# A change to a kernel

A Trainium2 kernel in raw Bass. Each change is traced through the code before it is run; then its result is given, and at the end why.

## The inputs

From the reference program:

~~~python
D_MODEL = 2048
BATCH = 1
SEQ = 256
DEPTH = 1
ATTN_HEADS = 8
HEAD_DIM = 128
ATTN_WIDTH = ATTN_HEADS * HEAD_DIM
CONV_WIDTH = D_MODEL // 2
CONV_K = 3
MOBA_BLOCK = 256
MOBA_TOP_K = 3
QUERY_CHUNK = 64
D_FF = 4 * D_MODEL
PLE_DIM = 256
RMS_EPS = 1e-6
IN_SIZES = (ATTN_WIDTH, ATTN_WIDTH, ATTN_WIDTH, CONV_WIDTH, CONV_WIDTH, CONV_WIDTH, D_MODEL, D_MODEL)
IN_COLS = sum(IN_SIZES)
N_MIXERS = 2
N_META = 16
CONV_WIDTH_2 = 31
HEAD_DIM_2 = 64
N_HEADS = D_MODEL // HEAD_DIM_2
N_KV_HEADS = N_HEADS // 8
GROUP = N_HEADS // N_KV_HEADS
WINDOW = 128
BLOCK = 128
N_BUCKETS = 32
MAX_DISTANCE = 128
D_FF_2 = ((8 * D_MODEL + 3 * 256 - 1) // (3 * 256)) * 256
QKV_WIDTH = (N_HEADS + 2 * N_KV_HEADS) * HEAD_DIM_2
LN_EPS = 1e-5
NEG_INF = -1e30
_drawn_inputs = setup_inputs
def setup_inputs(seed=0):
    out = dict(first_inputs(seed))
    for name, value in second_inputs(seed + 1).items():
        if name != "x":
            out[name + "_2"] = value
    return out
def setup_inputs(seed=0):
    import zlib
    import numpy as np
    out = dict(_drawn_inputs(seed))
    spreads = {}
    factors = {'g_q': 8.0,
     'g_k': 8.0,
     'g_ple': 8.0,
     'conv_b_in_2': 4.461,
     'conv_b_dw_2': 2.784,
     'conv_ln_g_2': 4.317,
     'conv_ln_b_2': 4.998,
     'conv_b_out_2': 3.063,
     'norm_mix_pre_2': 4.579,
     'norm_mix_post_2': 5.173,
     'norm_ffn_pre_2': 4.368,
     'norm_ffn_post_2': 6.367}
    for name, (base, spread) in spreads.items():
        noise = np.random.default_rng([zlib.crc32(name.encode()), seed]).standard_normal(out[name].shape)
        drawn = base * np.exp(spread * noise) if base else spread * noise
        out[name] = jnp.asarray(drawn.astype(out[name].dtype))
    for name, factor in factors.items():
        out[name] = (out[name] * factor).astype(out[name].dtype)
    return out
~~~

## The kernel

This version passes the check below. Parts that the changes do not touch are left out, as marked.

~~~python
from contextlib import ExitStack
import concourse.bass as bass
from concourse import mybir
F32 = mybir.dt.float32
F32R = mybir.dt.float32r
ALU = mybir.AluOpType
ACT = mybir.ActivationFunctionType
AX_X = mybir.AxisListType.X
ds = bass.ds
P = 128
D = 2048
T = 256
KT = D // P
# ... lines 14 to 18 left out
META = 16
TM = T + META
TAPS2 = 31
FF2 = 5632
RMS_EPS, LN_EPS = 1e-6, 1e-5
SCALE = HD ** -0.5
NEG = -1e30
RING = 4
UNIT = 1024
# ... lines 28 to 36 stand in the diff
def plan():
    sizes = [("qkv", 12, 4), ("ga", 8, 4), ("ccx", 8, 4), ("cb", 4, 4), ("gc", 8, 4), ("attn_out", 8, 2),
             ("conv_out", 8, 2), ("w_o", 8, 4), ("ple", 8, 0.5)]
    for r in range(4):
        sizes += [(f"up{r}", 8, 4), (f"down{r}", 8, 4)]
    sizes += [("gate", 8, 4), ("conv2", 16, 4), ("out2", 8, 4)]
    for r, pairs in enumerate((8, 8, 6)):
        sizes += [(f"glu{r}", 2 * pairs, 4), (f"back{r}", 8, pairs // 2)]
    at, hp, unit = {}, 0, 0
    for name, n, per in sizes:
        at[name] = (hp, unit)
# ... lines 48 to 50 left out
def two_block_kernel(nc, io, out):
    at, _, UNITS = plan()
    with ExitStack() as ctx:
        def sb(name, shape, dt=F32, where=ctx):
            return where.enter_context(nc.sbuf_tensor(name, shape, dt))
        def sem(name):
            return ctx.enter_context(nc.semaphore(name))
        r = sb("r", [P, KT, T])
        A = sb("A", [P, KT, 2 * TM], F32R)
# ... lines 60 to 63 left out
        work = sb("work", [P, 12804])
        cross = sb("cross", [P, 2, T])
        s = sb("s", [P, 2, 2, TM])
        sq = sb("sq", [P, 2 * T])
        acc = sb("acc", [P, 2 * T])
        var = sb("var", [P, 2 * T])
        root = sb("root", [P, 2 * T])
        rstd = sb("rstd", [P, TM])
        ident = sb("ident", [P, P])
        ones_r = sb("ones_r", [P, P], F32R)
        three = sb("three", [P, 1])
        gv = sb("gv", [P, 2, P])
        taps2 = sb("taps2", [P, KT, TAPS2])
        small = sb("small", [P, 4, 2])
        with ExitStack() as early:
            mask = sb("mask", [P, 3 * P], F32, early)
            S = sb("S", [P, 3 * P], F32, early)
            PT = sb("PT", [P, 3 * P], F32, early)
            vt = sb("vt", [P, 2 * P], F32, early)
# ... lines 83 to 94 stand in the diff
        def area(a, n, w):
            return work[:, a:a + n * w].rearrange("p (n w) -> p n w", n=n)
        qkv = work[:, 0:24 * T].rearrange("p (a h t) -> p a h t", a=3, h=HEADS)
        qkv_flat = area(0, 24, T)
        GA = area(24 * T, KT, T)
        cr = area(40 * T, CT, T)
        cin = area(48 * T, 2, T + 2)
        GC = area(0, KT, T)
# ... lines 103 to 105 left out
        V1, V2 = work[:, 40 * T:40 * T + P], work[:, 40 * T + P:40 * T + 2 * P]
        taps_raw = work[0:TAPS2, 4096:4096 + D]
        meta_raw = work[0:META, 16 * T:16 * T + D]
        p_raw = work[:, 40 * T:42 * T].rearrange("p (a d) -> p a d", a=2)
        metaT = work[:, 42 * T:43 * T].rearrange("p (k t) -> p k t", t=META)
        meta_sq = work[:, 43 * T:44 * T].rearrange("p (k t) -> p k t", t=META)
        meta_acc = work[:, 44 * T:44 * T + META]
        cin2 = area(0, KT, LEN2)
# ... lines 114 to 122 stand in the diff
        tok = small
        vec = {}
        for row, name in enumerate(["g_mix", "g_mlp", "g_ple"]):
            vec[name] = (0, 16 * row)
        vec["b_in"], vec["b_dw"], vec["ln_g"], vec["ln_b"] = (0, 48), (0, 80), (0, 96), (0, 112)
        for row, name in enumerate(["b_out", "mix_pre", "mix_post", "ffn_pre", "ffn_post"]):
            vec[name] = (1, 16 * row)
        vec["g_q"], vec["g_k"], vec["w_conv"] = (1, 80), (1, 81), (1, 82)
        def col(name, i):
            half, c = vec[name]
            return gv[:, half, ds(c + i, 1)]
        loaded = [sem(f"loaded{i}") for i in range(RING)]
        hi_ready, lo_ready, unit_used = sem("hi_ready"), sem("lo_ready"), sem("unit_used")
        cross_out, evacuated = sem("cross_out"), sem("evacuated")
# ... lines 137 to 144 left out
        newton, rstd_ready = sem("newton"), sem("rstd_ready")
# ... lines 146 to 156 left out
        late_turned, late_hi, p_ready, ple_half = sem("late_turned"), sem("late_hi"), sem("p_ready"), sem("ple_half")
        meta_step, meta_sum, meta_var, meta_act = sem("meta_step"), sem("meta_sum"), sem("meta_var"), sem("meta_act")
        meta_acc_ready = sem("meta_acc_ready")
        meta_hi, meta_ready = sem("meta_hi"), sem("meta_ready")
# ... lines 161 to 167 stand in the diff
        corrected = sem("corrected")
        mean_ready, centred, ln_normed, ln_silu, ln_hi, ln_ready = (sem("mean_ready"), sem("centred"), sem("ln_normed"),
                                                                    sem("ln_silu"), sem("ln_hi"), sem("ln_ready"))
# ... lines 171 to 185 left out
        def _(sp):
            def load(n, slot, src, first=False):
                if not first:
                    sp.wait_ge(lo_ready, n - RING + 1)
                dst = stage[:, slot, :].rearrange("p (k n) -> p k n", k=src.shape[1])
                sp.dma_start(dst, src).then_inc(loaded[slot], 16)
# ... lines 192 to 262 left out
        def _(pe):
            def step(hp, j, n0, M, kt0=0, units=4, slot0=0, ready=None, after=None, meta=False):
                for u in range(units):
# ... lines 266 to 269 left out
                    for k in range(4):
# ... lines 271 to 273 left out
                        first, last = u == 0 and k == 0, u == units - 1 and k == 3
                        for m in range(2):
# ... lines 276 to 278 left out
                            if meta:
# ... lines 280 to 282 left out
                                done = nc.tensor.matmul(o, lo, M[:, kt, 0:TM], start=False, stop=last)
                            else:
                                nc.tensor.matmul(bank.rearrange("p (a t) -> p a t", a=2), hi, both_parts(M, kt),
                                                 start=first, stop=False)
                                done = nc.tensor.matmul(bank[:, T:2 * T], lo, M[:, kt, 0:T], start=False, stop=last)
# ... lines 288 to 296 left out
            def column_sums(k, last=0):
                pe.wait_ge(acc_ready, 9 * (k + 1))
                nc.tensor.matmul(xp[:, 0, 0:T], ones, acc[:, 0:T], start=True, stop=False)
                done = nc.tensor.matmul(xp[:, 0, 0:T], ones, acc[:, T:2 * T], start=False, stop=not last)
                if last:
                    pe.wait_ge(last_sq, last)
                    nc.tensor.matmul(xp[:, 0, 0:T], ones, root[:, 0:T], start=False, stop=False)
                    done = nc.tensor.matmul(xp[:, 0, 0:T], ones, root[:, T:2 * T], start=False, stop=True)
                done.then_inc(stat_ready, 1)
            pe.wait_ge(consts, 4)
            for c in range(4):
# ... lines 308 to 311 left out
                for kk in range(4):
                    for t in range(2):
                        kt = 4 * c + kk
                        o = (kk % 2) * T + t * P
                        done = nc.tensor.transpose(gp[:, 2 * j + kk // 2, o:o + P], xt[:, t, kt * P:kt * P + P], ident[:])
# ... lines 317 to 320 left out
            def past(h):
                return not isinstance(h, int) or h >= 1
            def norms(h):
                def f():
                    pe.wait_ge(qk_sq, 3 * h + 3)
                    if past(h):
                        pe.wait_ge(qk_var, h)
                    nc.tensor.matmul(xp[:, 0, :], ones_r[:], sq_parts[:, 0, :], start=True, stop=False)
                    nc.tensor.matmul(xp[:, 0, :], ones_r[:], sq_parts[:, 1, :], start=False, stop=True).then_inc(qk_sum, 1)
                return f
            def scores(h):
                def f():
                    pe.wait_ge(qk_hat, 2 * h + 2)
                    if past(h):
                        pe.wait_ge(masked, h)
                    nc.tensor.matmul(xp[:, 1, 0:P], qk[:, 0, 0:P], qk[:, 1, 0:P], start=True, stop=True)
                    nc.tensor.matmul(xp[:, 1, P:3 * P], qk[:, 0, P:T], qk[:, 1, :], start=True, stop=True).then_inc(scored, 1)
                return f
            def turn(h):
                def f():
                    pe.wait_ge(probs, 2 * h + 2)
                    pe.wait_ge(vh_ready, h + 1)
                    if past(h):
                        pe.wait_ge(pt_copied, 2 * h)
                    for c in range(3):
                        nc.tensor.transpose(xp[:, 2, c * P:c * P + P], S[:, c * P:c * P + P], ident[:])
                    nc.tensor.transpose(xp[:, 3, 0:P], vh[:, 0:P], ident[:])
                    nc.tensor.transpose(xp[:, 3, P:2 * P], vh[:, P:2 * P], ident[:]).then_inc(turned, 1)
                return f
            def output(h):
                def f():
                    pe.wait_ge(pt_copied, 2 * h + 2)
                    if past(h):
                        pe.wait_ge(attn_ready, h)
                    nc.tensor.matmul(xp[:, 3, T:2 * T], vt[:, 0:P], PT[:, 0:2 * P], start=True, stop=False)
                    nc.tensor.matmul(xp[:, 3, T + P:2 * T], vt[:, P:2 * P], PT[:, 2 * P:3 * P], start=False,
                                     stop=True).then_inc(pv_done, 1)
# ... lines 358 to 368 left out
            for k in range(KT):
                done = nc.tensor.transpose(xp[:, 3, k * TAPS2:(k + 1) * TAPS2], taps_raw[:, k * P:k * P + P],
# ... lines 371 to 394 left out
            for k in range(KT):
                done = nc.tensor.transpose(xp[:, 2, k * META:(k + 1) * META], meta_raw[:, k * P:k * P + P],
                                           ident[0:META, 0:META])
            done.then_inc(late_turned, 1)
# ... lines 399 to 401 left out
            nc.tensor.matmul(xp[:, 1, 0:META], ones, meta_acc, start=True, stop=True).then_inc(meta_sum, 1)
            pe.wait_ge(p_ready, 1)
            hp0, n0 = at["ple"]
            for u in range(4):
                pe.wait_ge(lo_ready, n0 + u + 1)
                for j in range(2):
                    pe.wait_ge(evacuated, XSLOTS + hp0 + 2 * u + j - 1)
                    for k in range(2):
                        for m in range(2):
# ... lines 411 to 413 left out
                            done = nc.tensor.matmul(gp[:, 2 * j + m, T:2 * T], wlo[:, u, c:c + P], pT[:, k, 0:T],
                                                    start=False, stop=(k == 1))
                    done.then_inc([ple_half, unit_used][j], 1)
            column_sums(1)
            with pe.Fori(0, 4) as rnd:
                for phase, M, ready in (("up0", B, (r_ready, 0, 4)), ("down0", A, (hidden_ready, 8 * rnd, 2))):
                    hp0, n0 = at[phase]
                    with pe.Fori(0, 4) as it:
                        for j in range(2):
                            step(hp0 + 16 * rnd + 2 * it + j, j, n0 + 64 * rnd + 8 * it + 4 * j, M, ready=ready)
# ... lines 424 to 426 left out
            pe.wait_ge(meta_ready, 1)
            def conv2(it, after=None):
                hp0, n0 = at["conv2"]
# ... lines 430 to 461 stand in the diff
                    done = nc.tensor.matmul(xp[:, 0, 0:T], ones, V[:, 2 * h + m, :], start=(h + m == 0), stop=(h + m == 7))
                return done
            pe.wait_ge(var_ready, 4)
# ... lines 465 to 469 left out
            def sums_of_squares(h):
                pe.wait_ge(ln_sq, h + 1)
                for m in range(2):
                    done = nc.tensor.matmul(xp[:, 1, 0:T], ones, [acc, root][h % 2][:, m * T:m * T + T],
# ... lines 474 to 478 left out
            for m in range(2):
                done = nc.tensor.matmul(xp[:, 0, T:2 * T], ones, V[:, KT - 2 + m, :], start=(m == 0), stop=(m == 1))
            done.then_inc(last_sum, 1)
# ... lines 482 to 496 left out
            def turn_r(t):
                for kt in range(KT):
                    done = nc.tensor.transpose(xp[:, kt // 4, (kt % 4) * P:(kt % 4) * P + P], r[:, kt, t * P:t * P + P], ident[:])
                done.then_inc(r_turned, 1)
# ... lines 501 to 508 left out
            def turn_f(t, c, kt_end):
                for kt in range(4 * c, kt_end):
                    k = kt % 4
                    done = nc.tensor.transpose((gp if t else xp)[:, c, k * P:k * P + P], F[:, kt, t * P:t * P + P], ident[:])
# ... lines 513 to 515 left out
            for c in range(3):
                done = turn_f(1, c, 4 * c + 4)
            pe.wait_ge(acc_ready, 9 * 7)
            for part_of in range(2):
# ... lines 520 to 522 left out
                for t in range(2):
                    for m in range(2):
                        done = nc.tensor.matmul(gp[:, 3, 2 * t + part_of:2 * t + part_of + 1], src[:, m * T + t * P:m * T + t * P + P],
# ... lines 526 to 535 left out
        def _(act):
# ... lines 537 to 545 left out
            def take_cross(hp, j, units_done, waited=None, bias=None):
# ... lines 547 to 550 left out
                else:
                    for m in range(2):
                        last = nc.scalar.activation(cross[:, m, :], gp[:, 2 * j + m, T:2 * T], ACT.Identity, bias=bias(m))
# ... lines 554 to 567 left out
            def root_of(k):
                act.wait_ge(inverse_ready, k + 1)
                nc.scalar.activation(root[:, 0:T], root[:, 0:T], ACT.Sqrt).then_inc(root_ready, 1)
            def apply_gain(src, gain, k, h, done):
# ... lines 572 to 575 left out
                for m in range(2):
                    t = src[:, ds(2 * h + m, 1), :]
                    last = nc.scalar.activation(t, t, ACT.Copy, scale=col(gain, 2 * h + m))
# ... lines 579 to 606 left out
            def past(h):
                return not isinstance(h, int) or h >= 1
# ... lines 609 to 643 left out
                def f(it, j):
                    if j == 0:
                        root_of(k)
                    tail(it, j)
# ... lines 648 to 652 left out
            nc.scalar.activation(taps2[:].rearrange("p k t -> p (k t)"), xp[:, 3, 0:KT * TAPS2], ACT.Copy).then_inc(vec_ready, 1)
# ... lines 654 to 662 left out
            def cb_tail(it, j):
                hp = 2 * it + j
                act.wait_ge(cb_mul, hp + 1)
                nc.scalar.activation(B[:, ds(CT + 2 * hp, 2), 0:T], s[:, j, :, 0:T], ACT.Copy).then_inc(cb_hi, 1)
            body("cb", 0, cb_tail, beside(8))
            body("cb", 1, cb_tail)
            def gc_tail(it, j):
                o = GC[:, ds(4 * it + 2 * j, 2), :]
                act.wait_ge(gc_ready, 2 * it + j + 1)
                nc.scalar.activation(o, o, ACT.Sigmoid).then_inc(gc_sig, 1)
            with act.Fori(0, 4) as it:
                body("gc", it, gc_tail)
            def attn_out_tail(hp, j):
                act.wait_ge(ga_ready, 8)
                nc.scalar.activation(GA[:, ds(2 * hp, 2), :], GA[:, ds(2 * hp, 2), :], ACT.Sigmoid).then_inc(ga_sig, 1)
            def conv_out_tail(hp, j):
                for back in (1, 0) if j == 3 else (1,) if j else ():
                    act.wait_ge(merged, hp - back + 1)
                    nc.scalar.activation(part(A, 0, 2 * (hp - back), 2), s[:, (j - back) % 2, :, 0:T],
                                         ACT.Copy).then_inc(merged_hi, 1)
            for phase, tail in (("attn_out", attn_out_tail), ("conv_out", conv_out_tail)):
                hp0, n0 = at[phase]
                with act.Fori(0, 2) as it:
                    for j in range(4):
                        n = n0 + 8 * it + 2 * j
                        convert(n, n0 // RING + 2 * it, 2, 2 * j)
                        take_cross(hp0 + 4 * it + j, j % 2, n + 2)
                        tail(4 * it + j, j)
# ... lines 691 to 700 stand in the diff
                    hi_of_r(0, B, "g_mlp", 2 * it + j)
            with act.Fori(0, 3) as it:
                body("w_o", it, w_o_tail)
            body("w_o", 3, w_o_tail)
            hp0, n0 = at["ple"]
# ... lines 706 to 713 left out
            nc.scalar.activation(root[:, T:TM], var[:, T:TM], ACT.Ln).then_inc(meta_act, 1)
            act.wait_ge(meta_act, 1)
            nc.scalar.activation(root[:, T:TM], root[:, T:TM], ACT.Exp, scale=-0.5).then_inc(meta_act, 1)
            def ffn1(rnd, last):
                hp0, n0 = at["up0"]
                with act.Fori(0, 4) as it:
                    for j in range(2):
# ... lines 721 to 724 left out
                        nc.scalar.activation(part(A, 0, 4 * it + 2 * j, 2), s[:, j, :, 0:T], ACT.Copy).then_inc(up_hi, 1)
                hp0, n0 = at["down0"]
                with act.Fori(0, 4) as it:
                    for j in range(2):
                        n = n0 + 64 * rnd + 8 * it + 4 * j
                        convert(n, n0 // RING + 16 * rnd + 2 * it + j)
                        take_cross(hp0 + 16 * rnd + 2 * it + j, j, n + 4)
                        if last:
                            hi_of_r(32, B, "g_ple", 2 * it + j)
            with act.Fori(0, 3) as rnd:
                ffn1(rnd, False)
            ffn1(3, True)
            def gate_tail(it, j):
# ... lines 738 to 784 stand in the diff
            for h in range(8):
                if h < 7:
                    act.wait_ge(centred, h + 1)
# ... lines 788 to 791 left out
                nc.scalar.activation([acc, root][h % 2][:].rearrange("p (m t) -> p m t", m=2), V[:, 2 * h:2 * h + 2, :],
                                     ACT.Square).then_inc(ln_sq, 1)
            root_of(4)
            for c in range(8):
                act.wait_ge(ln_normed, c + 1)
                for kt in (2 * c, 2 * c + 1):
                    nc.scalar.activation(V[:, kt, :], V[:, kt, :], ACT.Silu, scale=col("ln_g", kt),
                                         bias=col("ln_b", kt)).then_inc(ln_silu, 1)
                act.wait_ge(ln_silu, 2 * c + 2)
                nc.scalar.activation(part(B, 0, 2 * c, 2), V[:, 2 * c:2 * c + 2, :], ACT.Copy).then_inc(ln_hi, 1)
# ... lines 802 to 812 left out
            act.wait_ge(evacuated, XSLOTS + hp0 + 8)
# ... lines 814 to 843 left out
            def copy_r(t):
                act.wait_ge(r_turned, t + 1)
                nc.scalar.activation(rt[:, t, :], xp[:].rearrange("p b f -> p (b f)"), ACT.Copy).then_inc(rt_copied, 1)
# ... lines 847 to 866 left out
        def _(dve):
            def take_lo(n, slot):
                dve.wait_ge(hi_ready, n + 1)
                nc.vector.tensor_tensor(wlo[:, slot, :], stage[:, slot, :], whi[:, slot, :].bitcast(F32),
                                        ALU.subtract).then_inc(lo_ready, 1)
            def convert(n0, units=4, slot0=0):
                for u in range(units):
                    if not isinstance(n0, int) or n0 + u + RING < UNITS:
                        take_lo(n0 + u + RING, (slot0 + u) % RING)
            def add_up(hp, j, dst):
                dve.wait_ge(cross_out, hp + 1 - no_cross[0])
                nc.vector.tensor_tensor(dst, gp[:, 2 * j:2 * j + 2, 0:T], cross[:], ALU.add).then_inc(evacuated, 1)
# ... lines 879 to 885 stand in the diff
                    for u in range(4):
                        take_lo(n0 + 8 * it + 4 * j + RING + u, u)
                        if units and 4 * j + u in units:
# ... lines 889 to 891 left out
            def variance(k, n, eps, bank=0, plus=None):
                dve.wait_ge(stat_ready, n + 1)
                if plus is None:
                    nc.vector.tensor_scalar(var[:, 0:T], xp[:, bank, 0:T], 4.0 / D, 4.0 * eps, ALU.mult, ALU.add).then_inc(var_ready, 1)
                else:
                    nc.vector.scalar_tensor_tensor(var[:, 0:T], xp[:, bank, 0:T], 4.0 / D, plus, ALU.mult, ALU.add).then_inc(var_ready, 1)
# ... lines 898 to 915 stand in the diff
                for kt in range(4 * c, 4 * c + 4):
                    dve.wait_ge(x_hi, kt + 1)
                    nc.vector.scalar_tensor_tensor(A[:, kt, TM:TM + T], r[:, kt, :], col("g_mix", kt),
                                                   A[:, kt, 0:T].bitcast(F32), ALU.mult, ALU.subtract).then_inc(h1_ready, 1)
                take_lo(c, c)
            def normed_into(dst, ready, first=None):
                def tail(hp, it, j):
                    d = dst(it, j)
# ... lines 924 to 928 left out
            def past(h):
                return not isinstance(h, int) or h >= 1
            def norms(h):
                def variances():
# ... lines 933 to 935 left out
                    nc.vector.tensor_scalar(var[:], xp[:, 0, :], 4.0 / HD, 4.0 * RMS_EPS, ALU.mult, ALU.add).then_inc(qk_var, 1)
                return variances
            def hat(h):
                def hats():
# ... lines 940 to 942 left out
                    for i, g in enumerate(("g_q", "g_k")):
                        nc.vector.scalar_tensor_tensor(qk[:, i:i + 1, :], qkv[:, i, ds(h, 1), :], col(g, 0),
                                                       root[:, i * T:(i + 1) * T].unsqueeze(1), ALU.mult, ALU.mult).then_inc(qk_hat, 1)
                return hats
            def scores(h):
                def maxima():
# ... lines 949 to 951 left out
                    nc.vector.tensor_tensor(S[:], xp[:, 1, 0:3 * P], mask[:], ALU.add).then_inc(masked, 1)
# ... lines 953 to 988 left out
            def ccx_tail(hp, it, j):
# ... lines 990 to 992 left out
                four = s[:].rearrange("p j m t -> p (j m) t")[:, :, 0:T]
# ... lines 994 to 1065 left out
            nc.vector.tensor_reduce(meta_acc, meta_sq.rearrange("p k t -> p t k"), AX_X, ALU.add).then_inc(meta_acc_ready, 1)
# ... lines 1067 to 1078 left out
            nc.vector.tensor_scalar(var[:, T:TM], xp[:, 1, 0:META], 4.0 / D, 4.0 * RMS_EPS, ALU.mult, ALU.add).then_inc(meta_var, 1)
            def ffn1(rnd, last):
                hp0, n0 = at["up0"]
                with dve.Fori(0, 4) as it:
                    for j in range(2):
# ... lines 1084 to 1091 left out
                        nc.vector.tensor_tensor(part(A, 1, 4 * it + 2 * j, 2), t, part(A, 0, 4 * it + 2 * j, 2).bitcast(F32),
                                                ALU.subtract).then_inc(hidden_ready, 1)
# ... lines 1094 to 1101 left out
            def gate_tail(hp, it, j):
                h, t, rr = 2 * it + j, s[:, j, :, 0:T], r[:, ds(4 * it + 2 * j, 2), :]
                add_up(hp, j, t)
                nc.vector.tensor_tensor(t, t, by_rstd(), ALU.mult).then_inc(gate_normed, 1)
                dve.wait_ge(gate_sig, h + 1)
# ... lines 1107 to 1157 stand in the diff
            mean, square = sq[:, 0:T], sq[:, T:2 * T]
            nc.vector.tensor_scalar(mean, xp[:, 0, T:2 * T], 1.0 / D, None, ALU.mult).then_inc(mean_ready, 1)
            dve.wait_ge(mean_ready, 1)
            nc.vector.scalar_tensor_tensor(square, mean, -4.0, mean, ALU.mult, ALU.mult).then_inc(mean_ready, 1)
            dve.wait_ge(mean_ready, 2)
            nc.vector.tensor_scalar(square, square, 4.0 * LN_EPS, None, ALU.add).then_inc(corrected, 1)
            dve.wait_ge(corrected, 1)
            variance(4, 5, LN_EPS, bank=1, plus=square)
            for c in range(8 + 3):
# ... lines 1167 to 1170 left out
                if c >= 3:
                    h = c - 3
                    dve.wait_ge(ln_hi, h + 1)
                    nc.vector.tensor_tensor(part(B, 1, 2 * h, 2), V[:, 2 * h:2 * h + 2, :], part(B, 0, 2 * h, 2).bitcast(F32),
                                            ALU.subtract).then_inc(ln_ready, 1)
            dve.wait_ge(lo_ready, at["out2"][1] + RING)
# ... lines 1177 to 1189 left out
            def glu(rnd, it, hp_done=0, units=None):
                def tail(hp, it, j):
# ... lines 1192 to 1197 left out
                    four = s[:].rearrange("p j m t -> p (j m) t")[:, :, 0:T]
# ... lines 1199 to 1257 left out
        def _(pool):
# ... lines 1259 to 1268 left out
            for c in (0, 2):
                last = nc.gpsimd.affine_select(out=mask[:, c * P:c * P + P], in_=mask[:, c * P:c * P + P],
# ... lines 1271 to 1290 left out
            def squares(h):
# ... lines 1292 to 1295 left out
                nc.gpsimd.tensor_tensor(two(sq), x, x, ALU.mult).then_inc(qk_sq, 1)
                nc.gpsimd.tensor_tensor(two(sq_parts[:, 0, :]), x, x, ALU.mult).then_inc(qk_sq, 1)
                pool.wait_ge(qk_sq, 3 * h + 2)
                nc.gpsimd.tensor_tensor(sq_parts[:, 1, :], sq[:], sq_parts[:, 0, :].bitcast(F32), ALU.subtract).then_inc(qk_sq, 1)
                pool.wait_ge(qk_sq, 3 * h + 3)
            def refine(h):
                pool.wait_ge(qk_root, h + 1)
                nc.gpsimd.tensor_tensor(sq[:], root[:], root[:], ALU.mult).then_inc(qk_newton, 1)
                pool.wait_ge(qk_newton, 3 * h + 1)
                nc.gpsimd.tensor_tensor(sq[:], sq[:], var[:], ALU.mult).then_inc(qk_newton, 1)
                pool.wait_ge(qk_newton, 3 * h + 2)
                nc.gpsimd.tensor_tensor(sq[:], three[:].broadcast_to([P, 2 * T]), sq[:], ALU.subtract).then_inc(qk_newton, 1)
                pool.wait_ge(qk_newton, 3 * h + 3)
                nc.gpsimd.tensor_tensor(root[:], root[:], sq[:], ALU.mult).then_inc(qk_rstd, 1)
                pool.wait_ge(qk_rstd, h + 1)
            def values(h):
# ... lines 1312 to 1314 left out
                nc.gpsimd.tensor_copy(vh[:].unsqueeze(1), qkv[:, 2, ds(h, 1), :]).then_inc(vh_ready, 1)
# ... lines 1316 to 1325 left out
            def squares_of_r(k, c0, nsq):
                clear(k)
                with pool.Fori(0, 8) as h:
                    pool.wait_ge(r_updated, c0 + h + 1)
                    add_squares(k, h, r[:, ds(2 * h, 2), :], nsq)
# ... lines 1331 to 1337 stand in the diff
            pool.wait_ge(meta_step, 2)
            nc.gpsimd.tensor_tensor(mt, mt, mv, ALU.mult).then_inc(meta_step, 1)
            pool.wait_ge(meta_step, 3)
            nc.gpsimd.tensor_tensor(mt, three[:].broadcast_to([P, META]), mt, ALU.subtract).then_inc(meta_step, 1)
            pool.wait_ge(meta_step, 4)
            nc.gpsimd.tensor_tensor(my, my, mt, ALU.mult)
            half, c = vec["mix_pre"]
            nc.gpsimd.tensor_tensor(metaT, metaT, gv[:, half, c:c + KT].unsqueeze(2).broadcast_to([P, KT, META]),
                                    ALU.mult).then_inc(meta_step, 1)
            pool.wait_ge(meta_step, 5)
# ... lines 1348 to 1354 stand in the diff
            def take_lo(n, slot):
# ... lines 1356 to 1383 stand in the diff
                nc.gpsimd.tensor_tensor(v, v, var[:, T:2 * T].unsqueeze(1).broadcast_to([P, 2, T]), ALU.subtract).then_inc(centred, 1)
            pool.wait_ge(mean_ready, 1)
            for h in range(8):
                v = V[:, 2 * h:2 * h + 2, :]
                pool.wait_ge(ln_sq, h + 1)
                nc.gpsimd.tensor_tensor(v, v, sq[:, 0:T].unsqueeze(1).broadcast_to([P, 2, T]), ALU.subtract).then_inc(mean_taken, 1)
            clear(6)
            for h in range(7):
                pool.wait_ge(evacuated, XSLOTS + at["out2"][0] + h + 1)
                add_squares(4, h, U[:, 2 * h:2 * h + 2, :], 32, 2 if h == 6 else 1)
            for h in range(8):
                pool.wait_ge(post_normed, h + 1)
                o = r[:, 2 * h:2 * h + 2, :]
                nc.gpsimd.tensor_tensor(o, o, U[:, 2 * h:2 * h + 2, :], ALU.add).then_inc(r_updated, 1)
            clear(7)
            for h in range(8):
                pool.wait_ge(post_sq, h + 1)
                pool.wait_ge(acc_ready, 9 * 5 + h + 1)
                nc.gpsimd.tensor_tensor(two(acc), two(acc), U[:, 2 * h:2 * h + 2, :], ALU.add).then_inc(acc_ready, 1)
# ... lines 1403 to 1406 left out
            for i, (c, t) in enumerate(OUT_POOL):
                o = ot[:, t, 512 * c:512 * c + 512]
                pool.wait_ge(scaled, i + 1)
                nc.gpsimd.tensor_tensor(o, o, rt[:, t, 512 * c:512 * c + 512], ALU.add).then_inc(out_ready, 1)
# ... lines 1411 to 1429 left out
~~~

## The check

Each version is built for the chip and then run in the instruction-level simulator with its race detector on. The run must end, and the outputs must be finite and agree with the reference within bounds. A version can fail by a data race, a semaphore race, a deadlock, NaN or inf, wrong values, a read of memory that it has not written, or a refusal by the build. The simulator fills memory that was never written with NaN and refuses most reads of bytes that still belong to an earlier tile.

## Change 1, to the kernel above

~~~diff
--- before.py
+++ after.py
@@ -28,9 +28,10 @@
 HPW = 256
 PAD2 = TAPS2 - 1 - META
 LEN2 = PAD2 + META + T
-PE_TAPS = 2
-PE_LAST = 14
+PE_TAPS = 4
+PE_MORE = 16
 DVE_TAPS = TAPS2 - PE_TAPS
+LAST_TAPS = TAPS2 - PE_TAPS - PE_MORE
 FIRST14 = (KT - 2) * P
 OUT_POOL = ((2, 1), (3, 1))
 XSLOTS = 4
@@ -83,12 +84,13 @@
             qk = sb("qk", [P, 2, T], F32, early)
             vh = sb("vh", [P, T], F32, early)
         pT = sb("pT", [P, 2, 2 * T], F32R)
+        diag = sb("diag", [P, 2 * PE_TAPS, P])
         gp = ctx.enter_context(nc.psum_tensor("gp", [P, 4, 512], F32))
         xp = ctx.enter_context(nc.psum_tensor("xp", [P, 4, 512], F32))
         ones = ones_r[:].bitcast(F32)
         sq_parts = B[:, KT - 2:KT, :]
-        def part(M, which, i, n):
-            a = which * (TM if M is A else T)
+        def part(M, which, i, n, meta=0):
+            a = which * (TM if M is A else T) + meta
             return M[:, i:i + n, a:a + T] if isinstance(i, int) else M[:, ds(i, n), a:a + T]
         def both_parts(M, kt):
             return M[:, kt, :].rearrange("p (a t) -> p a t", a=2)[:, :, 0:T]
@@ -114,9 +116,8 @@
         V = area(KT * LEN2, KT, T)
         U = area(KT * LEN2 + KT * T, KT, T)
         F = area(0, KT, T)
-        diag = area(KT * LEN2 + KT * T, 2 * PE_TAPS, P)
-        diag_at = KT * LEN2 + KT * T + 2 * PE_TAPS * P
-        diag_last = work[:, diag_at:diag_at + 2 * PE_LAST * P].rearrange("p (m a f) -> p m a f", m=2, a=PE_LAST)
+        diag_at = KT * LEN2 + KT * T
+        diag_last = work[:, diag_at:diag_at + 2 * PE_MORE * P].rearrange("p (m a f) -> p m a f", m=2, a=PE_MORE)
         rt = work[:, KT * T:KT * T + 2 * D].rearrange("p (a d) -> p a d", a=2)
         ot = work[:, KT * T + 2 * D:KT * T + 4 * D].rearrange("p (a d) -> p a d", a=2)
         table_ahead = work[:, 12800:12801]
@@ -161,7 +162,7 @@
         up_step, up_hi, hidden_ready = sem("up_step"), sem("up_hi"), sem("hidden_ready")
         gate_normed, gate_sig, gate_mul = sem("gate_normed"), sem("gate_sig"), sem("gate_mul")
         c2_normed, c2_sig, c2_ready, c2_pad = sem("c2_normed"), sem("c2_sig"), sem("c2_ready"), sem("c2_pad")
-        tap_done, v_ready = sem("tap_done"), sem("v_ready")
+        tap_done, v_ready, v_last = sem("tap_done"), sem("v_ready"), sem("v_last")
         ln_sq, ln_summed = sem("ln_sq"), sem("ln_summed")
         diag_ready, diag_last_ready, pe_tapped = sem("diag_ready"), sem("diag_last_ready"), sem("pe_tapped")
         centre_ready, last_centred, last_sum, mean_taken = sem("centre_ready"), sem("last_centred"), sem("last_sum"), sem("mean_taken")
@@ -430,32 +431,39 @@
                 for j in range(2):
                     step(hp0 + 2 * it + j, j, n0 + 8 * it + 4 * j, A, ready=(r_ready, 32, 4), meta=True,
                          after=after if j == 0 else None)
-            def taps(q):
+            def taps(q, half, free=True):
                 def f():
-                    pe.wait_ge(c2_ready, 2 * q + 2)
+                    pe.wait_ge(c2_ready, q + 1)
+                    pe.wait_ge(evacuated, XSLOTS + at["conv2"][0] + 2 * q + 2)
                     pe.wait_ge(diag_ready, 2 * PE_TAPS * q + 2 * PE_TAPS)
-                    if past(q):
-                        pe.wait_ge(tap_done, 2 * DVE_TAPS * (q - 1) + 4)
+                    if free:
+                        pe.wait_ge(v_ready, q - 1)
                     for m in range(2):
                         for a in range(PE_TAPS):
                             t = DVE_TAPS + a
-                            done = nc.tensor.matmul(xp[:, 2, m * T:m * T + T], diag[:, PE_TAPS * m + a, :],
+                            done = nc.tensor.matmul(xp[:, 2 + half, m * T:m * T + T], diag[:, PE_TAPS * m + a, :],
                                                     cin2[:, ds(2 * q + m, 1), t:t + T].rearrange("p k t -> p (k t)"),
                                                     start=(a == 0), stop=(a == PE_TAPS - 1))
                     done.then_inc(pe_tapped, 1)
                 return f
             def last_taps(m):
-                pe.wait_ge(c2_ready, 16)
+                pe.wait_ge(c2_ready, 8)
+                pe.wait_ge(evacuated, XSLOTS + at["conv2"][0] + 16)
                 pe.wait_ge(diag_last_ready, 2)
-                for a in range(PE_LAST):
-                    t = TAPS2 - PE_LAST + a
-                    done = nc.tensor.matmul(xp[:, 3, m * T:m * T + T], diag_last[:, m, a, :], cin2[:, KT - 2 + m, t:t + T],
-                                            start=(a == 0), stop=(a == PE_LAST - 1))
+                pe.wait_ge(v_ready, 6)
+                pe.wait_ge(diag_ready, 2 * PE_TAPS * 8)
+                for a in range(PE_MORE + PE_TAPS):
+                    w = diag_last[:, m, a, :] if a < PE_MORE else diag[:, PE_TAPS * m + a - PE_MORE, :]
+                    done = nc.tensor.matmul(xp[:, 3, m * T:m * T + T], w, cin2[:, KT - 2 + m, LAST_TAPS + a:LAST_TAPS + a + T],
+                                            start=(a == 0), stop=(a == PE_MORE + PE_TAPS - 1))
                 done.then_inc(pe_tapped, 1)
             conv2(0, {3: [lambda: column_sums(3)]})
-            conv2(1, {3: [taps(0)]})
-            with pe.Fori(2, 8) as it:
-                conv2(it, {3: [taps(it - 1)]})
+            conv2(1, {1: [taps(0, 0, free=False)]})
+            conv2(2, {1: [taps(1, 1, free=False)]})
+            conv2(3, {1: [taps(2, 0)]})
+            with pe.Fori(2, 4) as half:
+                conv2(2 * half, {1: [taps(2 * half - 1, 1)]})
+                conv2(2 * half + 1, {1: [taps(2 * half, 0)]})
             def sums_of_v(h):
                 pe.wait_ge(v_ready, h + 1)
                 for m in range(2):
@@ -691,10 +699,10 @@
             act.wait_ge(late_turned, 1)
             nc.scalar.activation(pT[:, :, 0:T], xp[:, 1, :].rearrange("p (k t) -> p k t", k=2), ACT.Copy).then_inc(late_hi, 1)
             nc.scalar.activation(metaT[:].rearrange("p k t -> p (k t)"), xp[:, 2, 0:KT * META], ACT.Copy).then_inc(late_hi, 1)
-            def hi_of_r(c0, M, gain, hp):
+            def hi_of_r(c0, M, gain, hp, meta=0):
                 act.wait_ge(r_updated, c0 + hp + 1)
                 for m in range(2):
-                    nc.scalar.activation(part(M, 0, 2 * hp + m, 1), r[:, ds(2 * hp + m, 1), :], ACT.Copy,
+                    nc.scalar.activation(part(M, 0, 2 * hp + m, 1, meta), r[:, ds(2 * hp + m, 1), :], ACT.Copy,
                                          scale=col(gain, 2 * hp + m)).then_inc(r_hi, 1)
             def w_o_tail(it, j):
                 if not (isinstance(it, int) and j == 1):
@@ -738,47 +746,51 @@
                 hp = 2 * it + j
                 act.wait_ge(gate_normed, hp + 1)
                 nc.scalar.activation(s[:, j, :, 0:T], s[:, j, :, 0:T], ACT.Sigmoid).then_inc(gate_sig, 1)
-                hi_of_r(40, A, "mix_pre", hp)
+                hi_of_r(40, A, "mix_pre", hp, META)
             body("gate", 0, gate_tail, {2: [lambda: root_of(2)]})
             act.wait_ge(meta_step, 6)
-            nc.scalar.activation(A[:, :, T:TM], metaT, ACT.Copy).then_inc(meta_hi, 1)
+            nc.scalar.activation(A[:, :, 0:META], metaT, ACT.Copy).then_inc(meta_hi, 1)
             with act.Fori(1, 4) as it:
                 body("gate", it, gate_tail)
             def gates(q):
                 act.wait_ge(c2_normed, q + 1)
                 for m in range(2):
-                    nc.scalar.activation(s[:, 1, m, :], s[:, 1, m, :], ACT.Sigmoid,
-                                         bias=col("b_in", KT + 2 * q + m)).then_inc(c2_sig, 1)
-                    nc.scalar.activation(s[:, 0, m, :], s[:, 0, m, :], ACT.Identity,
-                                         bias=col("b_in", 2 * q + m)).then_inc(c2_sig, 1)
-                if isinstance(q, int) and q == 7:
-                    return
-                if past(q):
+                    g = gp[:, 2 + m, 0:TM]
+                    nc.scalar.activation(g, g, ACT.Sigmoid, bias=col("b_in", KT + 2 * q + m)).then_inc(c2_sig, 1)
+            def diagonals(q, free=True):
+                if free:
                     act.wait_ge(pe_tapped, q)
                 for m in range(2):
                     for a in range(PE_TAPS):
                         nc.scalar.activation(diag[:, PE_TAPS * m + a, :], ident[:], ACT.Copy,
                                              scale=taps2[:, ds(2 * q + m, 1), DVE_TAPS + a]).then_inc(diag_ready, 1)
-            def conv2(it, first=False, q=None):
-                hp0, n0 = at["conv2"]
+            def take_v(q, half):
+                act.wait_ge(tap_done, 2 * DVE_TAPS * (q + 1))
+                for m in range(2):
+                    last = nc.scalar.activation(V[:, ds(2 * q + m, 1), :], xp[:, 2 + half:3 + half, m * T:m * T + T],
+                                                ACT.Identity, bias=col("b_dw", 2 * q + m))
+                last.then_inc(v_ready, 1)
+            def conv2(it, hooks):
+                n0 = at["conv2"][1]
                 for j in range(2):
-                    n, hp = n0 + 8 * it + 4 * j, hp0 + 2 * it + j
+                    n = n0 + 8 * it + 4 * j
                     for u in range(4):
                         take_hi(n + RING + u, n0 // RING + 2 * it + j + 1, u)
-                        if not first and j == 0 and u == 0:
-                            gates(it - 1 if q is None else q)
-                    act.wait_ge(unit_used, n + 4)
-                    act.wait_ge(evacuated, XSLOTS + hp)
-                    if not first:
-                        act.wait_ge(c2_ready, 2 * it)
-                    nc.scalar.activation(s[:, j, :, :], gp[:, 2 * j:2 * j + 2, 0:TM], ACT.Copy).then_inc(evacuated, 1)
-                if first:
-                    root_of(3)
-            conv2(0, True)
-            conv2(1)
-            with act.Fori(2, 8) as it:
-                conv2(it)
+                        for f in hooks.get(4 * j + u, ()):
+                            f()
+            conv2(0, {4: [lambda: root_of(3)], 5: [lambda: diagonals(0, free=False)]})
+            gates(0)
+            conv2(1, {5: [lambda: diagonals(1)]})
+            for it in (2, 3):
+                gates(it - 1)
+                conv2(it, {5: [lambda: diagonals(it)], 6: [lambda: take_v(it - 2, it % 2)]})
+            with act.Fori(2, 4) as half:
+                for odd in range(2):
+                    it = 2 * half + odd
+                    gates(it - 1)
+                    conv2(it, {5: [lambda: diagonals(it)], 6: [lambda: take_v(it - 2, odd)]})
             gates(7)
+            take_v(6, 0)
             act.wait_ge(stat_ready, 5)
             centre = var[:, T:2 * T]
             nc.scalar.activation(centre, xp[:, 0, 0:T], ACT.Copy, scale=1.0 / FIRST14).then_inc(centre_ready, 1)
@@ -879,7 +891,7 @@
                 dve.wait_ge(evacuated, XSLOTS + hp + 1)
             no_cross = [0]
             def by_rstd(n=2):
-                return rstd[:, 0:T].unsqueeze(1).broadcast_to([P, n, T])
+                return rstd[:, META:TM].unsqueeze(1).broadcast_to([P, n, T])
             def body(phase, it, tail, units=None):
                 hp0, n0 = at[phase]
                 for j in range(2):
@@ -898,18 +910,18 @@
                 dve.wait_ge(var_ready, k + 1)
                 nc.vector.reciprocal(root[:, 0:T], var[:, 0:T]).then_inc(inverse_ready, 1)
                 dve.wait_ge(root_ready, k + 1)
-                t, y, v = rstd[:, 0:T], root[:, 0:T], var[:, 0:T]
+                t, y, v = rstd[:, META:TM], root[:, 0:T], var[:, 0:T]
                 nc.vector.tensor_tensor(t, y, y, ALU.mult).then_inc(newton, 1)
                 dve.wait_ge(newton, 2 * k + 1)
                 nc.vector.scalar_tensor_tensor(t, t, -1.0, v, ALU.mult, ALU.mult).then_inc(newton, 1)
                 dve.wait_ge(newton, 2 * k + 2)
                 nc.vector.scalar_tensor_tensor(t, t, 3.0, y, ALU.add, ALU.mult).then_inc(rstd_ready, 1)
                 dve.wait_ge(rstd_ready, k + 1)
-            def lo_of_r(c0, M, gain, hp):
+            def lo_of_r(c0, M, gain, hp, meta=0):
                 for m in range(2):
                     dve.wait_ge(r_hi, 2 * c0 + 2 * hp + m + 1)
-                    nc.vector.scalar_tensor_tensor(part(M, 1, 2 * hp + m, 1), r[:, ds(2 * hp + m, 1), :],
-                                                   col(gain, 2 * hp + m), part(M, 0, 2 * hp + m, 1).bitcast(F32),
+                    nc.vector.scalar_tensor_tensor(part(M, 1, 2 * hp + m, 1, meta), r[:, ds(2 * hp + m, 1), :],
+                                                   col(gain, 2 * hp + m), part(M, 0, 2 * hp + m, 1, meta).bitcast(F32),
                                                    ALU.mult, ALU.subtract).then_inc(r_ready, 1)
             dve.wait_ge(vec_ready, 1)
             for c in range(4):
@@ -1107,51 +1119,77 @@
                 nc.vector.tensor_tensor(t, t, PP[:, ds(4 * it + 2 * j, 2), :], ALU.mult).then_inc(gate_mul, 1)
                 dve.wait_ge(gate_mul, h + 1)
                 nc.vector.tensor_tensor(rr, rr, t, ALU.add).then_inc(r_updated, 1)
-                lo_of_r(16, A, "mix_pre", h)
+                lo_of_r(16, A, "mix_pre", h, META)
             body("gate", 0, gate_tail, {2: [lambda: variance(2, 2, RMS_EPS)]})
             with dve.Fori(1, 4) as it:
                 body("gate", it, gate_tail)
+            for m in range(2):
+                nc.vector.tensor_tensor(diag_last[:, m, :, :], ident[:].unsqueeze(1).broadcast_to([P, PE_MORE, P]),
+                                        taps2[:, KT - 2 + m, LAST_TAPS:DVE_TAPS].unsqueeze(2).broadcast_to([P, PE_MORE, P]),
+                                        ALU.mult).then_inc(diag_last_ready, 1)
             variance(3, 3, RMS_EPS)
-            dve.wait_ge(meta_ready, 1)
-            for m in range(2):
-                nc.vector.tensor_tensor(diag_last[:, m, :, :], ident[:].unsqueeze(1).broadcast_to([P, PE_LAST, P]),
-                                        taps2[:, KT - 2 + m, TAPS2 - PE_LAST:TAPS2].unsqueeze(2).broadcast_to([P, PE_LAST, P]),
-                                        ALU.mult).then_inc(diag_last_ready, 1)
             dve.wait_ge(c2_pad, 1)
-            odd = sq[:].rearrange("p (m t) -> p m t", m=2)
-            def conv2(it, taps=DVE_TAPS):
-                last = taps < DVE_TAPS
-                dve.wait_ge(c2_ready, 2 * it + 2)
-                for tap in range(taps):
+            n2, hp2 = at["conv2"][1], XSLOTS + at["conv2"][0]
+            value = s[:, 0, :, :]
+            def conv_value(it):
+                dve.wait_ge(unit_used, n2 + 8 * it + 4)
+                nc.vector.tensor_tensor(value, gp[:, 0:2, 0:TM], rstd[:].unsqueeze(1).broadcast_to([P, 2, TM]),
+                                        ALU.mult).then_inc(evacuated, 1)
+            def conv_gate(it):
+                dve.wait_ge(unit_used, n2 + 8 * it + 8)
+                g = gp[:, 2:4, 0:TM]
+                nc.vector.tensor_tensor(g, g, rstd[:].unsqueeze(1).broadcast_to([P, 2, TM]), ALU.mult).then_inc(c2_normed, 1)
+            def gated(it):
+                dve.wait_ge(evacuated, hp2 + 2 * it + 1)
+                dve.wait_ge(c2_sig, 2 * it + 2)
+                for m in range(2):
+                    nc.vector.scalar_tensor_tensor(cin2[:, ds(2 * it + m, 1), PAD2:LEN2], value[:, m:m + 1, :],
+                                                   col("b_in", 2 * it + m), gp[:, 2 + m:3 + m, 0:TM], ALU.add,
+                                                   ALU.mult).then_inc([c2_ready, evacuated][m], 1)
+            def taps(q, half, a, b):
+                if a == 0:
+                    dve.wait_ge(c2_ready, q + 1)
+                    dve.wait_ge(evacuated, hp2 + 2 * q + 2)
+                    dve.wait_ge(pe_tapped, q + 1)
+                for tap in range(a, b):
                     for m in range(2):
-                        o = odd[:, m:m + 1, :] if tap % 2 else V[:, ds(2 * it + m, 1), :]
-                        i, w = cin2[:, ds(2 * it + m, 1), tap:tap + T], taps2[:, ds(2 * it + m, 1), tap]
-                        done = 2 * DVE_TAPS * it + 2 * tap + m
-                        if tap == 0:
-                            nc.vector.tensor_scalar(o, i, w, col("b_dw", 2 * it + m), ALU.mult, ALU.add).then_inc(tap_done, 1)
-                        elif tap == 1 and last:
-                            nc.vector.tensor_scalar(o, i, w, None, ALU.mult).then_inc(tap_done, 1)
-                        elif tap == 1:
-                            dve.wait_ge(pe_tapped, it + 1)
-                            nc.vector.scalar_tensor_tensor(o, i, w, xp[:, 2:3, m * T:m * T + T], ALU.mult,
-                                                           ALU.add).then_inc(tap_done, 1)
-                        else:
-                            dve.wait_ge(tap_done, done - 3)
-                            nc.vector.scalar_tensor_tensor(o, i, w, o, ALU.mult, ALU.add).then_inc(tap_done, 1)
-                dve.wait_ge(tap_done, 2 * DVE_TAPS * it + 2 * taps)
-                v = V[:, ds(2 * it, 2), :]
-                nc.vector.tensor_tensor(v, v, odd, ALU.add).then_inc(v_ready, 1)
-                dve.wait_ge(v_ready, it + 1)
-            conv2(0)
-            with dve.Fori(0, 3) as it:
-                conv2(2 * it + 1)
-                conv2(2 * it + 2)
-            conv2(7, TAPS2 - PE_LAST)
+                        o = xp[:, 2 + half:3 + half, m * T:m * T + T]
+                        if tap:
+                            dve.wait_ge(tap_done, 2 * DVE_TAPS * q + 2 * tap + m - 1)
+                        nc.vector.scalar_tensor_tensor(o, cin2[:, ds(2 * q + m, 1), tap:tap + T], taps2[:, ds(2 * q + m, 1), tap], o,
+                                                       ALU.mult, ALU.add).then_inc(tap_done, 1)
+            def conv2(it, half):
+                conv_value(it)
+                taps(it - 1, half, 0, 15)
+                conv_gate(it)
+                taps(it - 1, half, 15, 17)
+                gated(it)
+                taps(it - 1, half, 17, DVE_TAPS)
+            conv_value(0)
+            conv_gate(0)
+            gated(0)
+            conv2(1, 0)
+            with dve.Fori(1, 4) as half:
+                conv2(2 * half, 1)
+                conv2(2 * half + 1, 0)
+            dve.wait_ge(c2_ready, 8)
+            dve.wait_ge(evacuated, hp2 + 16)
+            for tap in range(LAST_TAPS):
+                for m in range(2):
+                    q = KT - 2 + m
+                    o, i, w = V[:, q:q + 1, :], cin2[:, q:q + 1, tap:tap + T], taps2[:, q:q + 1, tap]
+                    done = 2 * DVE_TAPS * 7 + 2 * tap + m
+                    if tap == 0:
+                        nc.vector.tensor_scalar(o, i, w, col("b_dw", q), ALU.mult, ALU.add).then_inc(tap_done, 1)
+                    else:
+                        dve.wait_ge(tap_done, done - 1)
+                        nc.vector.scalar_tensor_tensor(o, i, w, o, ALU.mult, ALU.add).then_inc(tap_done, 1)
+            dve.wait_ge(tap_done, 2 * DVE_TAPS * 7 + 2 * LAST_TAPS)
             no_cross[0] = 16
             v = V[:, KT - 2:KT, :]
             dve.wait_ge(pe_tapped, 9)
-            nc.vector.tensor_tensor(v, v, xp[:, 3, :].rearrange("p (m t) -> p m t", m=2), ALU.add).then_inc(v_ready, 1)
-            dve.wait_ge(v_ready, 9)
+            nc.vector.tensor_tensor(v, v, xp[:, 3, :].rearrange("p (m t) -> p m t", m=2), ALU.add).then_inc(v_last, 1)
+            dve.wait_ge(v_last, 1)
             dve.wait_ge(centre_ready, 1)
             nc.vector.tensor_tensor(v, v, var[:, T:2 * T].unsqueeze(1).broadcast_to([P, 2, T]), ALU.subtract).then_inc(last_centred, 1)
             dve.wait_ge(last_sum, 1)
@@ -1331,7 +1369,7 @@
             pool.wait_ge(late_hi, 2)
             nc.gpsimd.tensor_tensor(meta_sq, metaT, metaT, ALU.mult).then_inc(meta_step, 1)
             squares_of_r(1, 0, 8)
-            nc.gpsimd.memset(rstd[:, T:TM], 1.0)
+            nc.gpsimd.memset(rstd[:, 0:META], 1.0)
             mt, my, mv = sq[:, 0:META], root[:, T:TM], var[:, T:TM]
             pool.wait_ge(meta_act, 2)
             nc.gpsimd.tensor_tensor(mt, my, my, ALU.mult).then_inc(meta_step, 1)
@@ -1348,7 +1386,7 @@
             nc.gpsimd.tensor_tensor(metaT, metaT, my.unsqueeze(1).broadcast_to([P, KT, META]), ALU.mult).then_inc(meta_step, 1)
             squares_of_r(2, 32, 16)
             pool.wait_ge(meta_hi, 1)
-            nc.gpsimd.tensor_tensor(A[:, :, TM + T:2 * TM], metaT, A[:, :, T:TM].bitcast(F32), ALU.subtract).then_inc(meta_ready, 1)
+            nc.gpsimd.tensor_tensor(A[:, :, TM:TM + META], metaT, A[:, :, 0:META].bitcast(F32), ALU.subtract).then_inc(meta_ready, 1)
             squares_of_r(3, 40, 24)
             pool.wait_ge(gate_mul, 8)
             nc.gpsimd.memset(cin2[:, :, 0:PAD2], 0.0).then_inc(c2_pad, 1)
@@ -1356,28 +1394,11 @@
                 pool.wait_ge(hi_ready, n + 1)
                 nc.gpsimd.tensor_tensor(wlo[:, slot, :], stage[:, slot, :], whi[:, slot, :].bitcast(F32),
                                         ALU.subtract).then_inc(lo_ready, 1)
-            def gating(q):
-                pool.wait_ge(evacuated, XSLOTS + at["conv2"][0] + 2 * q + 2)
-                four = s[:].rearrange("p j m t -> p (j m) t")
-                nc.gpsimd.tensor_tensor(four, four, rstd[:].unsqueeze(1).broadcast_to([P, 4, TM]), ALU.mult).then_inc(c2_normed, 1)
-            def gated(q):
-                pool.wait_ge(c2_sig, 4 * q + 4)
-                o = cin2[:, ds(2 * q, 2), :]
-                for dst, a, b in ((o[:, :, PAD2 + META:LEN2], 0, T), (o[:, :, PAD2:PAD2 + META], T, TM)):
-                    nc.gpsimd.tensor_tensor(dst, s[:, 0, :, a:b], s[:, 1, :, a:b], ALU.mult).then_inc(c2_ready, 1)
             n0 = at["conv2"][1]
             pool.wait_ge(lo_ready, n0 + RING)
-            for u in range(8):
-                take_lo(n0 + RING + u, u % RING)
-            pool.wait_ge(rstd_ready, 4)
-            with pool.Fori(1, 8) as it:
-                gating(it - 1)
-                take_lo(n0 + RING + 8 * it, 0)
-                gated(it - 1)
-                for u in range(1, 8):
+            with pool.Fori(0, 8) as it:
+                for u in range(8):
                     take_lo(n0 + RING + 8 * it + u, u % RING)
-            gating(7)
-            gated(7)
             pool.wait_ge(centre_ready, 1)
             for h in range(7):
                 v = V[:, 2 * h:2 * h + 2, :]
~~~

### Trace

1. The hunks in order.
   - Constants: `PE_TAPS` 2→4, `PE_LAST` becomes `PE_MORE = 16`, so `DVE_TAPS = 27` and `LAST_TAPS = 31-4-16 = 11`.
   - `diag` becomes its own SBUF tensor [P, 8, 128]; `part` gains `meta`.
   - `diag_last` moves to the start of the U area, with 2*16*128 words.
   - New semaphore `v_last`.
   - PE: `taps(q, half, free)` writes bank `xp[:, 2+half]`; `last_taps` runs 20 matmuls into `xp[:, 3]`; the loop is reshaped.
   - ACT: `hi_of_r` gains meta; meta columns move to 0:META; `gates` works in place in gp banks 2 and 3; `diagonals`, `take_v` and a new `conv2` appear.
   - DVE: `by_rstd` and `t` move to `rstd[:, META:TM]`; `lo_of_r` gains meta; new `conv_value`, `conv_gate`, `gated`, `taps`.
   - Pool: `gating`/`gated` are removed, the memset moves to `rstd[:, 0:META]`, the metadata lo part moves.

2. Space. `diag` adds 8*128*4 = 4096 bytes per partition. Does it fit? The tensors sized by printed lines are r 16384, A 16*544*4 = 34816, work 51216, cross 2048, s 4352, sq/acc/var/root 8192, rstd 1088, ident and ones_r 1024, gv 1024, taps2 1984, pT 4096. The sum is about 126 KB before B, stage, whi and wlo. B is 16*512*4 = 32768. The stage, whi and wlo slots are 4*1024*4 = 16384 each if that is their shape, 49152 in all; their declarations are left out. That gives about 208000 of about 208 KiB. In bytes: 16384+34816+51216+2048+4352+8192+1088+1024+4+1024+1984+32+4096 = 126260; +32768 = 159028; +49152 = 208180; +4096 for diag = 212276. This omits the early tensors.

3. The early stack: mask 1536, S 1536, PT 1536, vt 1024, qk 2048, vh 1024 = 8704 bytes. It closes before `pT`, so pT and diag reuse its bytes: pT 4096 + diag 4096 = 8192 ≤ 8704. The peak is therefore governed by the early block, and it does not grow. The space question closes at the line `diag = sb("diag", ...)` after the early block. Step 2 counted pT and diag without that, so the old peak of 126260-4096+8704+32768+49152 = 212788 is the larger, within about 212,800. xt, if any, is unprinted.

4. Does diag overlap live early bytes? diag occupies early offsets 4096 to 8192: the end of PT (3072–4608), vt (4608–5632), qk (5632–7680), vh (7680–8704). The first write is ACT `diagonals(0)` in conv2(0), long after attention. PE, DVE and Pool last touch them in attention; ACT has since waited on `merged` and `r_updated`, which DVE increments after attention, and on `meta_step`, which Pool increments after it. The order closes.

5. diag_last at U: work 16*LEN2 + 16*T. LEN2 = 14+16+256 = 286; 4576+4096 = 8672; +4096 = 12768 ≤ 12804, and `table_ahead` at 12800 is outside. DVE now writes it directly after the gate body. Who else used work[8672:12768]? GC is 0..4096, PP (left out) is read by DVE itself in gate_tail. metaT is 42T = 10752..11008, and meta_sq is 11008..11264, meta_acc at 11264. These lie inside diag_last's range. The removed line was `dve.wait_ge(meta_ready, 1)` before the diag_last write.

6. Is the write of diag_last still ordered after Pool's last read of metaT? Pool order: meta steps, `metaT *= my`, then `squares_of_r(2, 32, 16)`, `wait meta_hi 1`, then `A[:, :, TM:TM+META] = metaT - A...` with `meta_ready`, then `squares_of_r(3, 40, 24)`, which waits `r_updated 41..48`. ACT reads metaT after gate body 0 with `meta_hi`. DVE's gate body it=1..3 runs `lo_of_r(16, A, ...)`, which waits `r_hi` at 2*16+2*hp+m+1. ACT increments r_hi in `hi_of_r`, in gate bodies 1..3, after issuing the metaT copy. ACT's copy completes before later r_hi increments on an in-order engine; its read is thus ordered by queue. Pool's subtract is different.

7. What does DVE see of Pool before the diag_last write? `variance(3, 3)` now comes after it, so `stat_ready` 4 does not help. Within gate bodies, DVE waits `hi_ready`, `cross_out`, `evacuated`, `gate_sig`, `gate_mul` and `r_hi`, besides the waits of `variance(2, 2, RMS_EPS)`. `lo_ready` in `body` comes from DVE's own take_lo. `variance(2, 2, RMS_EPS)` waits stat_ready 3, following `column_sums(2)`, which waits `acc_ready` 27 from `squares_of_r(2, ...)`, which precedes the meta_ready subtract. So variance(2) orders only what is before that subtract.

8. Do other engines carry the order? PE waits `meta_ready` after the gate matmuls, printed just before `def conv2`: `pe.wait_ge(meta_ready, 1)`. That is after all gate matmuls are issued, and DVE's gate tails depend on no PE work behind it. ACT in the gate body waits r_updated (DVE), gate_normed (DVE), evacuated (DVE), inverse_ready (DVE), unit_used (PE) and `loaded` (the loads). None needs Pool after squares_of_r(2). Pool's wait on `pool.wait_ge(meta_hi, 1)` is met after ACT's copy following gate body 0; the subtract then runs on [P,16,16] elements. Three more gate iterations, 24 weight units, separate it from DVE's write in time, but no semaphore does.

9. Could the gate-phase step have a hidden Pool wait? The gate call on PE lies in left-out lines (424–426). The printed waits around it are `ready=` on r_ready and hidden_ready, and the `meta_ready` wait behind it. Conv2's first `column_sums(3)` is at hook 3 of conv2(0), after `meta_ready`. Were `meta_ready` waited elsewhere, the deleted DVE wait would still have been the printed ordering. DVE's `c2_pad` wait comes only after the diag_last write and variance(3).

10. Overlap of bytes. diag_last m=0 covers 8672..10720; m=1 covers 10720..12768. metaT 10752..11008 sits in m=1's first two or so 128-word blocks. So the m=1 write conflicts with Pool's read of metaT. Does a detector need actual reach? A missing happens-before is a race on any schedule. Old diag_last began at 8672+512 = 9184 and ran to 12768, covering metaT too, which is why its wait preceded it.

11. PP: DVE's own gate_tail reads PP in program order; gate_mul waits `h + 1` cover them, and its write follows. p_raw at 40T = 10240..10752 was consumed by PE's transposes before ple, and pT in ple. These close.

12. The meta reorder. Old cin2 placed meta from T:TM; new order puts meta columns first, so A, rstd and cin2 PAD2:LEN2 (272 = TM) agree. `hi_of_r(..., META)` writes A 16..272, lo at 288..544. `both_parts` is not used for meta; step uses `M[:, kt, 0:TM]`. variance(3) writes rstd META:TM while Pool's memset of 0:META precedes acc/stat 2. Root T:TM is `my`, unaffected. This closes.

13. Taps. PE taps q waits `c2_ready q+1` and evacuated 2q+2; `gated` supplies c2_ready for m=0 and evacuated for m=1. Evacuated for it=1: conv_value gives 2it+1, gated gives 2it+2. PE writes bank 2+half with start/stop per m: the second m's start clears bits, but the first group is complete and DVE adds in place, so data stays. Bank reuse waits v_ready q-1, as bank parity needs. `conv2(1)` to `conv2(3)` have q=0 and 1 unguarded, 2 waits v_ready 1, which take_v(0) gives.

14. DVE taps(0) waits pe_tapped 1 and each tap on bank 2; PE writes taps(1) to bank 3. DVE's gate multiply on gp banks 2/3 follows unit_used. ACT's take_v(it-2) reads bank 2+it%2, while PE writes taps(it-1) into bank 2+(it-1)%2. Distinct. Deadlock check, it=2: gates(1) waits c2_normed 2; DVE conv2(1) conv_gate follows taps(0) up to 15. diagonals(2) waits pe_tapped 2, PE taps(1) within conv2(2) unit 1, needing v_ready none. This closes. `last_taps` waits v_ready 6, and take_v(5) in it=7 supplies it; bank 3 is then free. `diag_ready` 64 comes from diagonals(7), which waits pe_tapped 7, given by taps(6) in it=7. tap_done for the last: 54*7. This closes.

15. Ranking. The unordered pair is Pool's subtract reading `metaT` against DVE's `diag_last` write, from the removed `dve.wait_ge(meta_ready, 1)` and the move before `variance(3, 3)`. No printed wait replaces it. The rest of the protocol traced clean. The forecast is a data race on work[:, 10752:11008].

Verdict before the run: it fails with a data race (chance of passing: 17 in 100).

### Result

The version failed with a data race.

~~~text
RaceCondition: Single-core race (core 0)
WRITE(work) without proper synchronization with prior op READ(work) which is Pool instruction #138, but this WRITE is only synchronized with Pool instructions through #137.
Prior Instruction I-16535 :  PL TensorTensor wait:S[meta_hi]>=1 out=[dt.float32r@A_set+272:[[8704, 128], [544, 16], [1, 16]]] in=[dt.float32@work_set+10752:[[12804, 128], [1, 256]], dt.float32@A_set:[[8704, 128], [544, 16], [1, 16]]] op=AluOpType.subtract  update:S[meta_ready]++1
Current Instruction I-13559 : DVE TensorTensor out=[dt.float32@work_set+10720:[[12804, 128], [1, 2048]]] in=[dt.float32@ident_set:[[128, 128], [0, 16], [1, 128]], dt.float32@taps2_set+476:[[496, 128], [1, 16], [0, 128]]] op=AluOpType.mult  update:S[diag_last_ready]++1
~~~

## Trying a fix

Step 15 named this pair. Pool instruction #138 is the `meta_ready` subtract, reading `work` from 10752; the DVE write from 10720 is `diag_last` for m=1, ordered only through Pool #137. A repair must restore `dve.wait_ge(meta_ready, 1)` before both `diag_last` writes.

~~~diff
--- before.py
+++ after.py
@@ -1124,4 +1124,5 @@
             with dve.Fori(1, 4) as it:
                 body("gate", it, gate_tail)
+            dve.wait_ge(meta_ready, 1)
             for m in range(2):
                 nc.vector.tensor_tensor(diag_last[:, m, :, :], ident[:].unsqueeze(1).broadcast_to([P, PE_MORE, P]),
~~~

The count reaches 1 only when Pool's subtract has read `metaT`, and that subtract waited for ACT's `meta_hi` copy, so both readers precede the write. No cycle arises: Pool needs only `squares_of_r(2, 32, 16)` and `meta_hi`, which ACT signals between gate iterations, and DVE waits after its gate loop. No space is added. The remaining risk is a second fault in the rebuilt `conv2` protocol, hidden so far, or a left-out use of the moved `rstd` columns. Chance of passing: 80 in 100.

The patched version passed the check.

The passing run confirms the cause and, in the simulator, `conv2` and the moved columns; the patched version was not run on a chip. The patch cures the fault. "before both" is more than needed: m=0 ends at 10720, below `metaT`, so that write needed no wait for Pool's read. Nor must the wait return: both writes after `variance(3, 3, RMS_EPS)` would be ordered too. "needs only" omits the earlier `meta_act` and `meta_step` waits.

## Why change 1 failed

The deciding rule comes from the message, and the Trainium skill's overview agrees: engines run in parallel, and unsynchronized access to the same memory is a real hazard.

Before the change, two things protected the write: the deleted wait, and the place after `variance(3, 3, RMS_EPS)`, whose `stat_ready` is given by `column_sums(3)`, behind PE's own `meta_ready` wait.

On a chip `metaT` could be overwritten before Pool reads it, although three gate iterations make that improbable; not run.

The trace in hindsight. Steps 5 to 8 decide it: the overlap, the removed wait, and the lack of any substitute.

Step 10 says `metaT` sits in "m=1's first two or so 128-word blocks". The blocks start at 10720, 10848 and 10976, and `metaT` ends at 11008, so it touches three. Step 9 calls the deleted DVE wait "the printed ordering", but in the old place `variance(3, 3, RMS_EPS)` ordered the write as well, so the move counts as much as the deletion.

Steps 8 and 9 rest partly on left-out lines of the gate phase; the message confirms that nothing there ordered the pair. Step 2's stage, whi and wlo shapes were assumed. Step 3 says "xt, if any, is unprinted", but PE's printed transposes read `xt`; its declaration is left out. In step 12 the columns T:TM are those of `A`, `s` and `rstd`; the old `cin2` already held the metadata first, at `PAD2:PAD2 + META`. The doubts about space, the tap banks, `diag` and deadlock are settled for the simulator by the patched version, which differs from the failing one by one wait. No second fault showed.

To carry over. When a change moves a write into reused scratch to an earlier place or deletes a wait before it, compute the word ranges of old and new tenants and, where they overlap, name the waits, direct or through another engine, that order the write after the old tenant's last accesses on other engines.
